# A change to a kernel

A Trainium2 kernel in raw Bass. Each change is traced through the code before it is run; then its result is given, and at the end why.

## The inputs

From the reference program:

~~~python
D_MODEL = 1024
BATCH = 1
SEQ = 512
DEPTH = 1
D_CONV = 1024
CONV_K = 31
D_RNN = 1280
LRU_HEADS = 16
LRU_BLOCK = D_RNN // LRU_HEADS
LRU_CONV_K = 4
LRU_C = 8.0
D_FF = ((int(math.ceil(8 * D_MODEL / 3)) + 255) // 256) * 256
IN_SPLITS = (2 * D_CONV, D_RNN, D_RNN, D_MODEL, D_MODEL)
D_IN = sum(IN_SPLITS)
EPS = 1e-6
D_FF_2 = 2816
N_MOD = 9
GLA_HEADS = 4
GLA_DK = D_MODEL // 2
GLA_DV = D_MODEL
GLA_HK = GLA_DK // GLA_HEADS
GLA_HV = GLA_DV // GLA_HEADS
GLA_RANK = 16
GLA_TAU = 16.0
GLA_CHUNK = 64
FOX_HEADS = 16
FOX_HD = D_MODEL // FOX_HEADS
FOX_W = FOX_HEADS * FOX_HD
Q_BLOCK = 128
SPLITS = (GLA_DK, GLA_DK, GLA_DV, GLA_RANK, GLA_DV, FOX_W, FOX_W, FOX_W, FOX_HEADS, D_MODEL, D_MODEL)
IN_COLS = 2 * GLA_DK + 2 * GLA_DV + GLA_RANK + 3 * FOX_W + FOX_HEADS + 2 * D_MODEL
_drawn_inputs = setup_inputs
def setup_inputs(seed=0):
    out = dict(first_inputs(seed))
    for name, value in second_inputs(seed + 1).items():
        if name != "x":
            out[name + "_2"] = value
    return out
def setup_inputs(seed=0):
    import zlib
    import numpy as np
    out = dict(_drawn_inputs(seed))
    spreads = {}
    factors = {'norm1_g': 4.742,
     'b_in': 2.683,
     'conv_dw_b': 10.443,
     'conv_ln_g': 28.54,
     'conv_ln_b': 29.64,
     'conv_b_out': 20.989,
     'lru_conv_b': 3.307,
     'lru_ba': 29.467,
     'lru_bx': 25.29,
     'norm2_g': 11.569,
     'norm_f_g': 2.668,
     'g_post_2': 3.064,
     'b_a_2': 4.912,
     'b_f_2': 52.408,
     'g_gla_2': 64.879,
     'w_pb_2': 4.3}
    for name, (base, spread) in spreads.items():
        noise = np.random.default_rng([zlib.crc32(name.encode()), seed]).standard_normal(out[name].shape)
        drawn = base * np.exp(spread * noise) if base else spread * noise
        out[name] = __import__('jax').numpy.asarray(drawn.astype(out[name].dtype))
    for name, factor in factors.items():
        out[name] = (out[name] * factor).astype(out[name].dtype)
    return out
~~~

## The kernel

This version passes the check below. Parts that the changes do not touch are left out, as marked.

~~~python
from contextlib import ExitStack
import concourse.bass as bass
from concourse import mybir
F32 = mybir.dt.float32
F32R = mybir.dt.float32r
I32 = mybir.dt.int32
U8 = mybir.dt.uint8
ACT = mybir.ActivationFunctionType
ALU = mybir.AluOpType
AX_X = mybir.AxisListType.X
ds = bass.ds
P = 128
T = 512
D = 1024
KD = D // P
# ... lines 16 to 21 left out
PAD, LPAD = TAPS - 1, LTAPS - 1
EPS = 1e-6
GLA_HEADS, GLA_V = 4, 256
# ... lines 25 to 29 left out
SOME = 4 * P
# ... lines 31 to 45 left out
    p, t, panels, tiles = plan["rv"]
    plan["gab"] = (p + 8, t + 4, panels, tiles)
    return plan, total
PER_TURN = {"rv": (16, 2), "gab": (16, 2)}
def per_turn(name):
    return PER_TURN.get(name, (8, 1))
PLAN, NPANELS = make_plan()
LIES = [("win", 0, 72, 0), ("gates0", 0, 10, 104), ("ga", 0, 16, 72), ("gates1", 0, 10, 122), ("gb", 0, 16, 88),
        ("lruo", 0, 20, 140), ("convo", 0, 8, 114), ("convo", 8, 8, 132)]
X_FINAL = 3 * KD
COLS = {}
NCOLS = 0
for _n, _c in [("norm1_g", 8), ("b_in", 52), ("conv_dw_w", TAPS * 8), ("conv_dw_b", 8), ("conv_ln_g", 8),
               ("conv_ln_b", 8), ("conv_b_out", 8), ("lru_conv_w", LTAPS * 10), ("lru_conv_b", 10),
               ("lru_ba", 10), ("lru_bx", 10), ("lru_lambda", 10), ("norm2_g", 8), ("norm_f_g", 8),
               ("c_2", 8), ("b_ada_2", 72), ("g_pre_2", 24), ("g_post_2", 24), ("b_a_2", 4), ("g_gla_2", 8),
               ("b_f_2", 1)]:
    COLS[_n] = (NCOLS, _c)
    NCOLS += _c
FILL_A = {n: 8 * i for i, n in enumerate(["h1", "u2", "hf1", "hf2", "hmix2", "ob", "hf3"])}
FILL_B = {}
_b = 0
for _n, _c in [("xb", 10), ("yb", 10), ("mix", 8), ("ffn1a", FA), ("ffn1b", FB), ("ffn2a", FA), ("ffn2b", FB), ("oa", 8),
               ("merged", 8), ("ffn3a", FA), ("ffn3b", FB)]:
    FILL_B[_n] = _b
# ... lines 71 to 79 stand in the diff
    GLA_EXP += [f"ef{_l}", f"es{_l}"]
GLA_EXP += ["eo", "ao"] + [f"sq{_n}" for _n in range(4)] + [f"on{_n}" for _n in range(4)]
GLA_MM = [f"m{_l}" for _l in range(8)] + ["o0", "o1", "pv0", "pv1"]
GLA_CP = ["ms"] + [f"c{_l}" for _l in range(8)] + ["ao"]
def build(nc, stream, ada, xT, cols_d, consts_d, masks_d, wa2_d, out, spill_ga, spill_gb, spill_rv):
    ctx = ExitStack()
    with ctx:
        def sb(name, shape, dt=F32):
            return ctx.enter_context(nc.sbuf_tensor(name, shape, dt))
        def sem(name):
            return ctx.enter_context(nc.semaphore(name))
        raw = sb("raw", [P, RING, SOME])
        whi = sb("whi", [P, SRING, SOME], F32R)
        wlo = sb("wlo", [P, SRING, SOME], F32R)
        a_hi = sb("a_hi", [P, KD, T], F32R)
        a_lo = sb("a_lo", [P, KD, T], F32R)
        b_hi = sb("b_hi", [P, FA, T], F32R)
        b_lo = sb("b_lo", [P, FA, T], F32R)
        U_ST, X_ST = PAD + T, LPAD + T
        XR0 = (KD + 1) * U_ST
        X0 = XR0 + (KR + 1) * X_ST
        S0 = X0 + KR * T
        G_END = S0 + 9 * T
        G = sb("G", [P, G_END])
        sq = sb("sq", [P, 2, T])
# ... lines 105 to 118 left out
        def col(name, k):
            at, n = COLS[name]
            return cols[:, at + k:at + k + 1] if isinstance(k, int) else cols[:, ds(k + at, 1)]
        def tiles(at, n):
            return G[:, at:at + n * T].rearrange("p (n t) -> p n t", t=T)
        X = tiles(X0, KD)
        U = G[:, 0:XR0].rearrange("p (n t) -> p n t", t=U_ST)
        XR = G[:, XR0:X0].rearrange("p (n t) -> p n t", t=X_ST)
# ... lines 127 to 138 left out
        VA = G[:, 12 * T:20 * T].rearrange("p (n t) -> p n t", t=D)
# ... lines 140 to 148 left out
        ONH = G[:, 0:8 * T].rearrange("p (h t e) -> p h t e", h=GLA_HEADS, e=GLA_V)
        R2 = G[:, B0:B0 + 8 * T].rearrange("p (n t) -> p n t", t=D)
        VB = VA
# ... lines 152 to 157 left out
        ROWS, FROWS = [slice(0, 64), slice(64, 128)], [slice(64, 96), slice(32, 64)]
# ... lines 159 to 165 left out
        bank = [ctx.enter_context(nc.psum_tensor(f"bank{i}", [P, T], F32)) for i in range(6)]
        pair = ctx.enter_context(nc.psum_tensor("bank6", [P, 2 * T], F32))
# ... lines 168 to 196 left out
        stage_out = [sem("stage_out0"), sem("stage_out1")]
        conv_done = sem("conv_done")
        centred = sem("centred")
        u_silu = sem("u_silu")
        ix_done = sem("ix_done")
        decay = sem("decay")
        var_ready = sem("var_ready")
        root = sem("root")
        lru_done = sem("lru_done")
        first_taps = sem("first_taps")
        lam_e, silc = sem("lam_e"), sem("silc")
        ada_landed = [sem(f"ada_landed{i}") for i in range(ADA_SLOTS)]
        ada_used = sem("ada_used")
        ada_psum = sem("ada_psum")
        out_done = sem("out_done")
        low_out = sem("low_out")
        la_psum, la_z, la_ln = sem("la_psum"), sem("la_z"), sem("la_ln")
        gla_in = sem("gla_in")
        gla_first, gla_exp_first = sem("gla_first"), sem("gla_exp_first")
        gla_exp = sem("gla_exp")
        gla_mm = sem("gla_mm")
        gla_cp = sem("gla_cp")
        fox_nf, fox_s, fox_m, fox_p, fox_t, fox_pt, fox_o, fox_out = (
            sem(f"fox_{n}") for n in ("nf", "s", "m", "p", "t", "pt", "o", "out"))
        ob_t = sem("ob_t")
# ... lines 222 to 228 stand in the diff
        class Steps:
            def __init__(self, eng, s):
                self.eng, self.s, self.n, self.i, self.per = eng, s, 0, None, 0
            def next(self, ins):
                self.n += 1
                ins.then_inc(self.s, 1)
                self.eng.wait_ge(self.s, self.n if self.i is None else self.i * self.per + self.n)
            def behind(self, ins):
                self.n += 1
                ins.then_inc(self.s, 1)
                self.eng.wait_ge(self.s, self.n - 1 if self.i is None else self.i * self.per + self.n - 1)
            def all(self):
                self.eng.wait_ge(self.s, self.n if self.i is None else self.i * self.per + self.n)
            def begin(self, i, per):
                self.i, self.per, self.at = i, per, self.n
            def end(self, turns):
                assert self.n - self.at == self.per, (self.n - self.at, self.per)
                self.n += self.per * (turns - 1)
                self.i = None
        def wait_used(eng, name, i, s):
            eng.wait_ge(used, i * per_turn(name)[0] + (PLAN[name][0] + s + 1 + SRING))
        def wait_evac(eng, name, i, j):
            t = PLAN[name][1] + j
            eng.wait_ge(evac[t % 4], i * per_turn(name)[1] + (t // 4 + 2))
        def bank_of(name, j):
# ... lines 254 to 258 left out
        def _(sp):
            def load(base, i, s, at=0):
                p = base + s
                sp.wait_ge(lo_done, i * 8 + (p + 1))
                src = stream[p + at] if isinstance(i, int) else stream[ds(i * 8 + (p + at), 1)].rearrange("a p c -> p (a c)")
                sp.dma_start(raw[:, p % RING, :], src).then_inc(raw_landed[p % RING], 16)
            def load_run(base, n, at=0):
                whole = n // 8 * 8 if n >= 16 else 0
                if whole:
                    with sp.Fori(0, whole // 8) as i:
                        for s in range(8):
                            load(base, i, s, at)
                for s in range(whole, n):
                    load(base + s, 0, 0, at)
# ... lines 273 to 297 left out
        def _(pool):
# ... lines 299 to 323 left out
            at = 0
            for norm, stage, K in (("n1", "win", 0), ("n2", "mix", KD), ("post1", "dn2b", FB), ("pre2", "qka", 0),
                                   ("post2", "wout", KD),
                                   ("pre3", "gu3a", 0), ("post3", "dn3b", FB)):
                if K:
                    for k in range(1, KD - 1):
                        to = min(PLAN[stage][0] + ((k + 1) * K - 1) // 4 + 1 + AHEAD, NPANELS)
                        low_run(at, to)
                        add_up(NORM[norm], k)
                        at = to
                else:
                    to = PLAN[stage][0] + (AHEAD if at else 0)
                    low_run(at, to)
                    if norm != "n1":
                        add_pairs(NORM[norm])
                    at = to
                if stage == "win":
                    for k, to in zip(range(1, KD - 1), (32, 42, 52, 62, PLAN["ga"][0] + 6, PLAN["gb"][0] - 5)):
                        low_run(at, to)
                        at = to
# ... lines 344 to 348 left out
            low_run(at, NPANELS)
        @block.scalar
        def _(act):
# ... lines 352 to 388 left out
            def gates_turn(name, i, begun=0):
                for pr in range(2):
# ... lines 391 to 393 left out
                    act.activation(SIL[:, pr, :], bank_of(name, 2 * pr)[:, :], ACT.Silu)\
# ... lines 395 to 426 left out
            act.activation(small[:, 7, 0:8], cols[:, COLS["c_2"][0]:COLS["c_2"][0] + 8], ACT.Silu).then_inc(silc, 1)
# ... lines 428 to 519 left out
                if j < 3:
                    tick("ga", 1, 5 + j, 1)
            lru_gates(1)
            lru_decay(1, (0, 1))
            tick("gb", 0, 0, 1)
            lru_decay(1, (2, 3))
            tick("gb", 0, 1, 1)
            lru_decay(1, (4,))
            tick("gb", 0, 2, 2)
            lru_root(1)
            tick("gb", 0, 4, 1)
            for j in range(4):
                second_gate(0, j)
                if j < 3:
                    tick("gb", 0, 5 + j, 1)
            tick("gb", 1, 0, 5)
            for j in range(4):
                second_gate(1, j)
                if j < 3:
                    tick("gb", 1, 5 + j, 1)
            for s in range(k_panels(KR, KD)):
                tick("lruo", 0, s, 1)
                if s == 1:
                    for j in range(2):
                        act.wait_ge(stage_out[j], 16 * KD // 2)
# ... lines 545 to 555 stand in the diff
                if m < KD:
                    tick("convo", 0, 2 * m)
                if m:
                    act.wait_ge(b_val, m)
                    act.activation(b_hi[:, m - 1, :], tmp[:, (m - 1) % 2, :], ACT.Copy).then_inc(b_hi_w, 1)
            for m in range(KD):
                tick("mix", 0, 2 * m)
                wait_evac(act, "mix", 0, m)
                square(NORM["n2"], m, X[:, m, :])
            round_a("hf1", 16, name="gu1a")
            ffn(1, NORM["nf"])
            round_a("hf2", 24, lambda k: mods[:, k:k + 1], "gu2a")
            ffn(2, NORM["post1"])
            for k in range(KD):
                act.wait_ge(x_ready, KD + k + 1)
                pair_square(k, X[:, k, :])
            round_a("hmix2", 32, lambda k: mods[:, 24 + k:25 + k], "qka")
            for t in range(8):
                wide_tick("qka", t // 4, t % 4, 4 if t == 0 else 0)
                wait_used(act, "qka", t // 4, 4 + t % 4)
                act.activation(QK[:, t % 4 * 2 + t // 4, :], bank_of("qka", t)[:, :], ACT.Copy,
                               scale=float(P) ** -0.5 if t < 4 else 1.0).then_inc(evac_of("qka", t), 1)
            act.dma_start(wa2, wa2_d).then_inc(ld_w2, 16)
            tick("low", 0, 0)
            wait_used(act, "low", 0, 1)
# ... lines 581 to 591 left out
            for i in range(2):
                for s in range(8):
                    tick("va", i, s, 1)
                    if i == 0 and s < GLA_HEADS:
                        act.wait_ge(la_psum, s + 1)
                        act.activation(LA[:, s, :], bank[4 + s][:, :], ACT.Identity, bias=col("b_a_2", s)).then_inc(la_z, 1)
                    if i == 0 and s == 4:
                        act.wait_ge(la_z, GLA_HEADS)
# ... lines 600 to 606 left out
                for t in range(4):
                    act.activation(VA[:, t, i * SOME:(i + 1) * SOME], bank_of("va", t)[:, :], ACT.Copy)\
# ... lines 609 to 622 left out
            with act.Fori(0, GLA_HEADS) as i:
                tick("rv", i, 0)
                def wait_in(what):
                    act.wait_ge(gla_in, i * len(GLA_IN) + (GLA_IN.index(what) + 2))
# ... lines 627 to 636 left out
                for label in GLA_EXP:
# ... lines 638 to 644 left out
                    elif kind == "eo":
                        keep_rows(4)
                        wait_in("do")
                        ins = act.activation(E2[0], E2[0], ACT.Exp, scale=1 / TAU)
                    elif kind == "ao":
                        keep_rows(5)
                        keep_rows(6)
                        tick("rv", i, 14)
                        wait_mm("o1")
                        ins = act.activation(AO[:, 3 * P:6 * P], bank[7][:, 0:3 * P], ACT.Copy)
                    else:
                        out_ps = bank[4 + arg // 2][:, arg % 2 * GLA_V:(arg % 2 + 1) * GLA_V]
                        if kind == "sq":
                            wait_mm(f"pv{arg // 2}")
                            ins = act.activation(ON[:, arg, :], out_ps, ACT.Square, accum_out=small[:, 5, arg:arg + 1])
                        else:
                            wait_in("y")
                            ins = act.activation(ONH[:, ds(i, 1), arg, :].rearrange("p a e -> p (a e)"), out_ps, ACT.Copy,
                                                 scale=small[:, 6, arg:arg + 1])
                    ins.then_inc(gla_exp, 1)
                    if kind == "ao":
                        first_exps(i + 1)
                        keep_rows(7)
                    if kind == "es":
                        if arg in (5, 6):
                            keep_rows(2 * arg - 10)
                            keep_rows(2 * arg - 9)
                        tick("rv", i, 2 * arg - 2)
            for j in range(2):
# ... lines 674 to 683 stand in the diff
                for e in range(2):
                    ins = act.activation(to[ROWS[e], e, :], bank_of("qkb", j)[ROWS[e], :], ACT.Copy,
                                         scale=1.0 if j % 2 else FOX_HD ** -0.5)
                ins.then_inc(evac_of("qkb", j), 1)
            def fox_exp(u):
                n = (u % 4 + 1) * P
                act.wait_ge(fox_m, u + 1)
                act.wait_ge(fox_t, u + 1)
                act.activation(PR[:, u % 2, 0:n], bank[6 + u % 2][:, 0:n], ACT.Exp,
                               bias=small[:, 6, u % 4:u % 4 + 1], accum_out=small[:, 5, u % 4:u % 4 + 1])\
# ... lines 694 to 708 stand in the diff
                    tick("qkb", 0, 5 + m // 2, 1)
                if m == 5:
                    keep_qk(2)
            for u in range(UNITS + 1):
                if 2 <= u < UNITS:
                    fox_exp(u)
                if u:
                    w = u - 1
                    n = (w % 4 + 1) * P
                    act.wait_ge(fox_t, w + 3)
                    act.wait_ge(fox_o, w + 1)
                    act.activation(PT[:, w % 2, 0:n], bank[4 + w % 2][:, 0:n], ACT.Copy).then_inc(fox_pt, 1)
                if u == 1:
                    keep_qk(3)
                if u < UNITS - 16:
                    if u % 2 == 0:
                        tick("qkb", 0, 8 + u // 2, 1)
                elif u < UNITS and u % 4 < 3:
                    v = u - (UNITS - 16)
                    tick("pa", 0, 3 * (v // 4) + v % 4, 1)
                if u > 8 and u % 8 in (1, 3) and u // 8 < 7:
                    keep_qk(2 * (u // 8 + 1) + u % 8 // 2)
            act.wait_ge(fox_o, UNITS + 2)
            act.dma_start(GA2[:, :, :], spill_rv[:, 2 * KD:3 * KD, :]).then_inc(ld_ga, 16)
            act.dma_start(GB2[:, 4:8, :], spill_rv[:, 3 * KD:3 * KD + 4, :]).then_inc(ld_gb, 16)
# ... lines 734 to 761 left out
        def _(pe):
# ... lines 763 to 857 left out
            def broadcast(n, src=small[:, 1, 0:4], dst=BCAST, warm=0):
                keep_warm(warm)
                pe.wait_ge(st_ready, n)
                for j in range(4):
                    mm = pe.matmul(dst[:, j * P:(j + 1) * P], src[:, j:j + 1].to_broadcast([P, P]), ident,
# ... lines 863 to 901 left out
            sum_pairs(0, "n1")
            broadcast(1, warm=8)
            keep_warm(10)
            wide_stage("win", OPA, opa, FILL_A["h1"], 9)
            def lru_gates(half):
                name = f"gates{half}"
                for o in range(10):
                    m = o // 2
                    ks = [k for k in (m - 1, m, m + 1) if 0 <= k < 5]
                    bank_free(name, 0, o)
                    pe.wait_ge(opb, FILL_B["xb"] + 5 * half + ks[-1] + 1)
                    panel(name, 0, o, [5 * half + k for k in ks], bank_of(name, o)[:, :], OPB, True, True,
                          q0=ks[0] - m + 1)
            lru_gates(0)
            for i in range(2):
                wide_turn("ga", i, OPA, opa, FILL_A["h1"])
            lru_gates(1)
            for i in range(2):
                wide_turn("gb", i, OPA, opa, FILL_A["h1"])
            def statistics(p):
                if p == 3:
                    pe.wait_ge(conv_added, KD - 2)
                    sum_tile(0, SQ_ACC, None)
                    pe.wait_ge(conv_done, KD)
                    sum_tile(KD - 1, U[:, KD - 1, PAD:U_ST], mean_summed)
# ... lines 927 to 936 stand in the diff
            for m in range(KD):
                tile8("convo", 0, m, OPA, opa, FILL_A["u2"], m == 0)
            for m in range(KD):
                tile8("mix", 0, m, OPB, opb, FILL_B["mix"], m == 0)
            sum_up(NORM["n2"])
            broadcast(4, warm=8)
            keep_warm(10)
            ffn(1, NORM["nf"], True, FILL_A["hf1"])
            broadcast(5, src=small[:, 5, 0:4], warm=18)
            broadcast(6, src=small[:, 4, 0:4], dst=bank[6])
            keep_warm(6)
            ffn(2, NORM["post1"], False, FILL_A["hf2"])
            broadcast(7, warm=8)
            keep_warm(26)
            sum_pairs(1, "pre2")
            broadcast(8, warm=8)
            keep_warm(10)
            def row_panel(name, i, k, ops):
                hi, lo = ops
                p = PLAN[name][0] + k
                pe.wait_ge(lo_done, i * per_turn(name)[0] + (p + 1 + RING))
                for j in range(4):
                    if k == 0:
                        bank_free(name, i, j)
                    c = slice(j * P, (j + 1) * P)
# ... lines 962 to 973 left out
            for h in range(GLA_HEADS):
# ... lines 975 to 979 left out
            pe.wait_ge(la_z, GLA_HEADS)
            with pe.Fori(0, GLA_HEADS) as i:
                def wait_in(what):
                    pe.wait_ge(gla_in, i * len(GLA_IN) + (GLA_IN.index(what) + 2))
# ... lines 984 to 991 left out
                def wait_exp(what):
                    pe.wait_ge(gla_exp, i * len(GLA_EXP) + (GLA_EXP.index(what) + 2))
# ... lines 994 to 1027 left out
                        mm = pe.matmul(out_ps, a, VA[:, j, ds(i * GLA_V, GLA_V)], start=j == 0, stop=j == t)
                    if t % 2:
                        mm.then_inc(gla_mm, 1)
            def scores(u):
                h, t = u // 4, u % 4
                n = (t + 1) * P
                q, k = QH[h // 2 % 2][:, h % 2, :], KH[h // 2 % 2][:, h % 2, :]
                s_ps = bank[6 + u % 2][:, 0:n]
                pe.wait_ge(fox_p, u + 1)
                if t == 0:
                    pe.wait_ge(fox_nf, h + 1)
                    wait_evac(pe, "qkb", 0, h // 2 * 2)
                    wait_evac(pe, "qkb", 0, h // 2 * 2 + 1)
                pe.matmul(s_ps, q[:, t * P:(t + 1) * P], k[:, 0:n], start=True, stop=True).then_inc(fox_s, 1)
            def qk_half(q):
                j, k = q // 4, 2 * (q % 4)
                if k == 0:
                    bank_free("qkb", 0, j)
                panel("qkb", 0, q // 2, (k, k + 1), bank_of("qkb", j)[:, :], OPA, k == 0, k == 6, q0=k % 4,
                      done=q % 2 == 1)
            def pa_panel(p):
                if p % 2 == 0:
                    bank_free("pa", 0, p // 2)
                half = p % 2
                panel("pa", 0, p, range(4 * half, 4 * half + 4), bank_of("pa", p // 2)[:, :], OPB, half == 0, half == 1)
# ... lines 1053 to 1070 stand in the diff
            for u in range(UNITS):
                h, t = u // 4, u % 4
                pe.wait_ge(fox_p, u + 3)
                if u < 2:
                    pe.wait_ge(b_val, 2 * KD - 1 + u)
                pe.wait_ge(fox_out, u + 1)
                for j in range(t + 1):
                    c = slice(j * P, (j + 1) * P)
                    mm = pe.transpose(bank[4 + u % 2][:, c], PR[:, u % 2, c], ident)
                mm.then_inc(fox_t, 1)
                if u < UNITS - 2:
                    scores(u + 2)
                if u < UNITS - 16:
                    qk_half(16 + u)
                elif u % 4 < 3:
                    if u == UNITS - 16:
                        pe.wait_ge(opb, FILL_B["oa"] + KD)
                    pa_panel(3 * ((u - (UNITS - 16)) // 4) + u % 4)
                pe.wait_ge(fox_pt, u + 3)
                for j in range(t + 1):
                    mm = pe.matmul(bank[4 + u % 2][:, 0:FOX_HD], PT[:, u % 2, j * P:(j + 1) * P],
                                   VB[:, j, h * FOX_HD:(h + 1) * FOX_HD], start=j == 0, stop=j == t)
                mm.then_inc(fox_o, 1)
            pe.wait_ge(fox_out, UNITS + 2)
            for m in range(KD):
# ... lines 1096 to 1114 left out
        def _(dve):
# ... lines 1116 to 1122 left out
            def rsqrt(value, n, scale, out=None):
# ... lines 1124 to 1132 left out
                ins = dve.scalar_tensor_tensor(out=y, in0=a, scalar=1.875, in1=y, op0=ALU.add, op1=ALU.mult)
# ... lines 1134 to 1143 left out
            def lo_a(fill, k, shift=None):
                dve.wait_ge(a_hi_w, FILL_A[fill] + k + 1)
                if shift is None:
                    ins = dve.tensor_tensor(a_lo[:, k, :], tmp[:, k % 2, :], a_hi[:, k, :].bitcast(F32), ALU.subtract)
                else:
                    ins = dve.scalar_tensor_tensor(out=a_lo[:, k, :], in0=tmp[:, k % 2, :], scalar=shift(k),
# ... lines 1150 to 1161 left out
            def ada_block(i, mod0, s):
# ... lines 1163 to 1167 left out
                else:
                    ins = dve.scalar_tensor_tensor(out=ADA_SUM if s == 7 else ADA_ACC, in0=ADA[:, slot, :], scalar=c,
# ... lines 1170 to 1172 left out
            def gate_pair(name, i, pr, at):
                wait_evac(dve, name, i, 2 * pr)
                wait_used(dve, name, i, 5 + 2 * pr)
                dve.wait_ge(opb, i * 2 + (at + pr - 1))
                dve.tensor_tensor(tmp[:, pr, :], SIL[:, pr, :], bank_of(name, 2 * pr + 1)[:, :], ALU.mult)\
                   .then_inc(evac_of(name, 2 * pr + 1), 1)
                dve.wait_ge(b_hi_w, i * 2 + (at + pr + 1))
# ... lines 1180 to 1192 left out
            def ffn(n, with_ada):
                for half, K in (("a", FA), ("b", FB)):
# ... lines 1195 to 1197 left out
                    at = FILL_B[f"ffn{n}{half}"]
                    mod0 = 0 if half == "a" else 6
                    if ada_turns:
# ... lines 1201 to 1204 left out
                        def ada_turn(i, first):
                            for s in range(6):
                                ada_block(i, mod0, s)
                            gate_pair(name, i, 0, at)
# ... lines 1209 to 1212 left out
                            gate_pair(name, i, 1, at)
# ... lines 1214 to 1219 left out
                    if turns > ada_turns:
                        with dve.Fori(ada_turns, turns) as i:
                            for pr in range(2):
                                gate_pair(name, i, pr, at)
                    filled["b"] = at + K
# ... lines 1225 to 1278 left out
            def conv_taps(m, lo, hi):
                dst = U[:, m, PAD:U_ST]
                even, odd = conv_banks(m)
                for k in range(lo, hi):
# ... lines 1283 to 1292 left out
                    else:
                        ins = dve.scalar_tensor_tensor(out=tmp[:, 0, :] if k == TAPS - 2 else acc, in0=src, scalar=wk,
                                                       in1=acc, op0=ALU.mult, op1=ALU.add)
                    own.behind(ins)
                    if k == TAPS - 1:
                        own.all()
                        dve.tensor_tensor(dst, even, tmp[:, 0, :], ALU.add).then_inc(conv_done, 1)
# ... lines 1300 to 1313 left out
            def lru_conv(m):
                wait_evac(dve, "win", 0, 16 + m)
                dst, acc = XR[:, m, LPAD:X_ST], bank[4 + m % 2][:, :]
                for k in range(LTAPS):
# ... lines 1318 to 1320 left out
                    else:
                        ins = dve.scalar_tensor_tensor(out=dst if k == LTAPS - 1 else acc, in0=src,
# ... lines 1323 to 1325 left out
                dve.tensor_copy(b_hi[:, m, :], dst).then_inc(b_hi_w, 1)
                dve.wait_ge(b_hi_w, m + 1)
                dve.tensor_tensor(b_lo[:, m, :], dst, b_hi[:, m, :].bitcast(F32), ALU.subtract).then_inc(opb, 1)
# ... lines 1329 to 1441 left out
            def residual(b):
                for k in range(KD + 1):
                    if k < KD:
                        ins = dve.scalar_tensor_tensor(out=Y[:, k, :], in0=Y[:, k, :], scalar=derived[:, 3 + b, k:k + 1],
# ... lines 1446 to 1467 left out
            for s, n in ((gla_exp, 1), (gla_mm, 1), (rows_out[0], 16), (rows_out[1], 16)):
                dve.memset(small[:, 4, 0:1], 0.0).then_inc(s, n)
                dve.wait_ge(s, n)
            for h in range(GLA_HEADS):
# ... lines 1472 to 1482 left out
            for e in range(2):
                at = FROWS[e].start
                own.next(dve.tensor_tensor(small[FROWS[e], 7, :], ident[FROWS[e], at:at + 16], ident[FROWS[e], at + 16:at + 32],
                                           ALU.add))
            def begin_head(i):
                for n, ins in enumerate((
# ... lines 1489 to 1491 left out
                        lambda: below(1))):
# ... lines 1493 to 1496 left out
            def below(l):
                m = P >> l
                b = blocks(BC, l)
                return dve.tensor_tensor(blocks(E2[l % 2], l), b, b[:, :, m - 1:m].to_broadcast([P, T // (2 * m), 2 * m]),
                                         ALU.subtract)
            begin_head(0)
            with dve.Fori(0, GLA_HEADS) as i:
                made, copied = [0], [0]
                def give(label, ins):
                    assert GLA_IN[made[0]] == label, (GLA_IN[made[0]], label)
                    made[0] += 1
                    ins.then_inc(gla_in, 1)
                    dve.wait_ge(gla_in, i * len(GLA_IN) + (made[0] + 1))
                def copy(label, ins):
                    assert GLA_CP[copied[0]] == label, (GLA_CP[copied[0]], label)
                    copied[0] += 1
                    ins.then_inc(gla_cp, 1)
                    dve.wait_ge(gla_cp, i * len(GLA_CP) + (copied[0] + 1))
                def wait_exp(what):
                    dve.wait_ge(gla_exp, i * len(GLA_EXP) + (GLA_EXP.index(what) + 2))
                def wait_mm(what):
                    dve.wait_ge(gla_mm, i * len(GLA_MM) + (GLA_MM.index(what) + 2))
                q_h = QK[:, ds(i * 2, 1), :].rearrange("p a t -> p (a t)")
                k_h = QK[:, ds(i * 2 + 1, 1), :].rearrange("p a t -> p (a t)")
                def level(l):
                    wait_mm(f"m{l}")
                    dve.memset(small[:, 4, 1:2], 0.0)
                    copy(f"c{l}", dve.copy_predicated(
                        AD.rearrange("p (c t) -> p c t", t=P),
# ... lines 1526 to 1533 stand in the diff
                        dve.wait_ge(gla_exp_first, i * len(GLA_EXP_FIRST) + 2)
                    else:
                        wait_exp(f"ef{l}")
                    give(f"k{l}", dve.tensor_tensor(blocks(KQ, l)[:, :, 0:m], blocks(k_h, l)[:, :, 0:m],
                                                    blocks(E2[l % 2], l)[:, :, 0:m], ALU.mult))
                    if l == 1:
                        dve.wait_ge(gla_exp_first, i * len(GLA_EXP_FIRST) + 3)
                    else:
# ... lines 1542 to 1547 stand in the diff
                        b = BC.rearrange("p (n m) -> p n m", m=P)
                        give("do", dve.tensor_tensor(E2[0].rearrange("p (n m) -> p n m", m=P),
                                                     b[:, :, P - 1:P].to_broadcast([P, 4, P]), b, ALU.subtract))
                    if l < 7:
                        level(l)
                for n, (at, c) in enumerate(((0, 1), (3, 2), (5, 3))):
                    give(f"x{n}", dve.tensor_tensor(QX[:, at * P:(at + 1) * P], q_h[:, c * P:(c + 1) * P],
                                                    EB[:, c * P:(c + 1) * P], ALU.mult))
                for n, (at, src, c) in enumerate(((4, 5, 2), (1, 3, 1), (2, 4, 1))):
                    give(f"x{n + 3}", dve.tensor_scalar(QX[:, at * P:(at + 1) * P], QX[:, src * P:(src + 1) * P],
                                                        EB[:, (c + 1) * P - 1:(c + 1) * P], None, ALU.mult))
                wait_exp("eo")
                wait_mm("m7")
                give("kd", dve.tensor_tensor(KQ[:, 0:3 * P], k_h[:, 0:3 * P], E2[0][:, 0:3 * P], ALU.mult))
                level(7)
                begin_head(i + 1)
                wait_mm("o0")
                copy("ao", dve.tensor_copy(AO[:, 0:3 * P], bank[6][:, 0:3 * P]))
                wait_exp("sq3")
                own.begin(i, RSQRT_STEPS)
                rsqrt(small[:, 5, 0:4], 4, 1.0 / GLA_V)
                own.end(GLA_HEADS)
                give("y", dve.tensor_copy(small[:, 6, 0:4], small[:, 1, 0:4]))
                assert made[0] == len(GLA_IN) and copied[0] == len(GLA_CP)
            def forget_sums(h):
                if h >= 4:
                    dve.wait_ge(fox_s, 4 * (h - 3))
                rows = FROWS[h % 2]
                dve.tensor_scalar(KH[h // 2 % 2][rows, h % 2, :], FHL[rows, :].bitcast(F32),
                                  small[rows, 7, h:h + 1], None, ALU.mult).then_inc(fox_nf, 1)
            def beside_heads(pair):
                q, k = QH[pair], KH[pair]
                for e in range(2):
                    empty = slice(96, 128) if e == 0 else slice(0, 32)
                    dve.memset(q[FROWS[e], e, :], 1.0)
                    dve.memset(q[empty, e, :], 0.0)
                    dve.memset(k[empty, e, :], 0.0)
            def maximum(u):
                t = u % 4
                s_ps = bank[6 + u % 2]
                dve.wait_ge(fox_s, u + 1)
                own.next(dve.tensor_tensor(s_ps[:, t * P:(t + 1) * P], s_ps[:, t * P:(t + 1) * P], tri, ALU.add))
                dve.tensor_reduce(small[:, 6, t:t + 1], s_ps[:, 0:(t + 1) * P], AX_X, ALU.max, negate=True)\
                   .then_inc(fox_m, 1)
            def keep_pa(m):
                wait_used(dve, "pa", 0, 2 * m + 1)
                dve.tensor_copy(pa_out(m), bank_of("pa", m)[:, :]).then_inc(evac_of("pa", m), 1)
# ... lines 1595 to 1611 stand in the diff
                if m < KD:
                    dve.wait_ge(oa_t, m + 1)
                    if m >= 2:
                        dve.wait_ge(opb, FILL_B["oa"] + m - 1)
                    dve.tensor_scalar(tmp[:, m % 2, :], bank[4 + m % 2][:, :], col("g_gla_2", m), None, ALU.mult)\
                       .then_inc(b_val, 1)
                if m:
# ... lines 1619 to 1629 stand in the diff
                own.next(dve.reciprocal(small[:, 1, u % 2:u % 2 + 1], small[:, 5, t:t + 1]))
                dve.tensor_scalar(OB[:, t, h * FOX_HD:(h + 1) * FOX_HD], bank[4 + u % 2][:, 0:FOX_HD],
                                  small[:, 1, u % 2:u % 2 + 1], None, ALU.mult).then_inc(fox_out, 1)
                if u in beside:
                    keep_pa(beside.index(u))
            for m in range(KD):
                dve.wait_ge(a_hi_w, FILL_A["ob"] + m + 1)
                dve.tensor_tensor(a_lo[:, m, :], bank[6 + m % 2][:, :], a_hi[:, m, :].bitcast(F32), ALU.subtract)\
                   .then_inc(opa, 1)
                if m == 4:
                    keep_pa(6)
            keep_pa(7)
            for m in range(KD + 1):
                if m < KD:
                    dve.wait_ge(gate2, 2 * m + 2)
                    wait_evac(dve, "pa", 0, m)
                    own.next(dve.tensor_tensor(GA2[:, m, :], pa_out(m), GA2[:, m, :], ALU.mult))
                    wait_used(dve, "pb", 0, 2 * m + 1)
                    dve.wait_ge(opb, FILL_B["merged"] + m - 1)
                    dve.tensor_tensor(tmp[:, m % 2, :], bank_of("pb", m)[:, :], gb2(m), ALU.mult)\
                       .then_inc(evac_of("pb", m), 1)
                    wait_evac(dve, "pb", 0, m)
                    dve.tensor_tensor(tmp[:, m % 2, :], tmp[:, m % 2, :], GA2[:, m, :], ALU.add).then_inc(b_val, 1)
                if m:
                    dve.wait_ge(b_hi_w, FILL_B["merged"] + m)
# ... lines 1655 to 1664 left out
def lay_panels(w):
# ... lines 1666 to 1670 left out
    return t.reshape(-1, 4, P, P).transpose(0, 2, 1, 3).reshape(-1, P, SOME)
def lay_rows(w):
    K, N = w.shape
    return w.reshape(K // P, P, N // SOME, SOME).transpose(2, 0, 1, 3).reshape(-1, P, SOME)
def lay_wide(w):
    p = lay_panels(w)
    return p.reshape(-1, 4, 2, P, SOME).transpose(0, 2, 1, 3, 4).reshape(-1, P, SOME)
# ... lines 1678 to 1681 left out
def turns(a, b):
    import numpy as np
    return np.stack([a.reshape(-1, 8, P, SOME), b.reshape(-1, 8, P, SOME)], 1).reshape(-1, P, SOME)
def lay_gates(wa, wx, half):
    import numpy as np
    out = []
    for m in range(5 * half, 5 * half + 5):
        for w in (wa, wx):
# ... lines 1690 to 1696 left out
            out.append(blocks.transpose(1, 0, 2).reshape(P, SOME))
    return np.stack(out)
def kernel(**inputs):
# ... lines 1700 to 1716 left out
    at = np.cumsum([0, 512, 512, 1024, 16, 1024, 1024, 1024, 1024, 16, 1024, 1024])
    q_a, k_a, v_a, a_low, r_a, q_b, k_b, v_b, f_b, gate_a, gate_b = (w2[:, at[i]:at[i + 1]] for i in range(11))
# ... lines 1719 to 1763 left out
~~~

## The check

Each version is built for the chip and then run in the instruction-level simulator with its race detector on. The run must end, and the outputs must be finite and agree with the reference within bounds. A version can fail by a data race, a semaphore race, a deadlock, NaN or inf, wrong values, a read of memory that it has not written, or a refusal by the build. The simulator fills memory that was never written with NaN and refuses most reads of bytes that still belong to an earlier tile. The race detector takes semaphore waits and drains, with what follows from them, as order. Queue order serves between TensorE's matmuls and transposes, except in the row-tile case below; on another engine it does not order a compute instruction's write after an earlier compute instruction's read, whatever the distance. It also counts as data races, when nothing orders them, two engines on one PSUM bank and 32-partition quadrant, reads included; two matmuls from different row tiles of one tiling mode into one bank and quadrant; and two Pool instructions in which different Q7 cores both read or both write the same 16 partitions, the cores being counted from each operand's start partition. A wait on an engine's compute instruction covers its earlier compute instructions. Most reads of SBUF or PSUM bytes last written under another tensor's name are refused, padding included.

## Change 1, to the kernel above

~~~diff
--- before.py
+++ after.py
@@ -71,9 +71,9 @@
     _b += _c
 NORM = {n: i for i, n in enumerate(["n1", "ln", "n2", "nf", "post1", "pre2", "post2", "pre3", "post3"])}
 GLA_FIRST, GLA_EXP_FIRST = ["bc", "kc", "d1"], ["eb", "ef1", "es1"]
-GLA_IN = ["d2"]
+GLA_IN = []
 for _l in range(1, 8):
-    GLA_IN += [f"k{_l}", f"q{_l}"] + ([f"d{_l + 2}"] if _l < 6 else ["do"] if _l == 6 else [])
+    GLA_IN += [f"k{_l}", f"q{_l}"] + (["d2"] if _l == 1 else []) + ([f"d{_l + 2}"] if _l < 6 else ["do"] if _l == 6 else [])
 GLA_IN += [f"x{_n}" for _n in range(6)] + ["kd", "y"]
 GLA_EXP = []
 for _l in range(2, 8):
@@ -222,7 +222,7 @@
         rows_out = [sem("rows_out0"), sem("rows_out1")]
         gate2 = sem("gate2")
         f_split, ld_f = sem("f_split"), sem("ld_f")
-        ld_r, r_silu = sem("ld_r"), sem("r_silu")
+        ld_r, r_silu = [sem("ld_r0"), sem("ld_r1")], sem("r_silu")
         r_prod = sem("r_prod")
         oa_t = sem("oa_t")
         ld_v = sem("ld_v")
@@ -545,11 +545,11 @@
                     act.wait_ge(opb, FILL_B["yb"] + KR)
                     act.dma_start(GA[:, :, :], spill_ga).then_inc(ld_ga, 16)
                     act.dma_start(X[:, :, :], xT).then_inc(ld_x2, 16)
-                if s == 6:
-                    for k in range(KD):
+                if 6 <= s < 10:
+                    for k in (2 * s - 12, 2 * s - 11):
                         act.wait_ge(centred, k + 1)
                         square(NORM["ln"], k, U[:, k, PAD:U_ST])
-                for k in {10: (0,), 11: (1,), 12: (2, 3), 13: (4,), 14: (5, 6), 15: (7,)}.get(s, ()):
+                for k in {11: (0,), 12: (1,), 13: (2, 3), 14: (4,), 15: (5,), 16: (6, 7)}.get(s, ()):
                     act.wait_ge(a_val, 8 + k + 1)
                     act.activation(tmp[:, k % 2, :], tmp[:, k % 2, :], ACT.Silu, bias=col("conv_ln_b", k)).then_inc(u_silu, 1)
             for m in range(KD + 1):
@@ -674,10 +674,10 @@
                 act.wait_ge(rows_out[j], 16 * (4 * GLA_HEADS + 1))
             act.wait_ge(gla_first, (GLA_HEADS + 1) * len(GLA_FIRST))
             act.wait_ge(gla_exp_first, (GLA_HEADS + 1) * len(GLA_EXP_FIRST))
-            for dst, at, landed in ((R2, 0, ld_r), (VB, 8, ld_v)):
+            for dst, at, landed in ((R2, 0, ld_r), (VB, 8, [ld_v, ld_v])):
                 for g in range(2):
                     act.dma_start(dst[:, :, g * SOME:(g + 1) * SOME], spill_rv[:, at + 4 * g:at + 4 * g + 4, :])\
-                       .then_inc(landed, 16)
+                       .then_inc(landed[g], 16)
             def keep_qk(j):
                 wait_used(act, "qkb", 0, 2 * j + 1)
                 to = (KH if j % 2 else QH)[j // 2 % 2]
@@ -694,15 +694,20 @@
                    .then_inc(fox_p, 1)
             for j in range(2):
                 tick("qkb", 0, 2 * j)
-                keep_qk(j)
-            act.wait_ge(ld_r, 32)
-            for t in range(4):
-                act.activation(R2[:, t, :], R2[:, t, :], ACT.Silu).then_inc(r_silu, 1)
+                if j == 0:
+                    keep_qk(0)
+                act.wait_ge(ld_r[j], 16)
+                for t in range(4):
+                    v = R2[:, t, j * SOME:(j + 1) * SOME]
+                    act.activation(v, v, ACT.Silu).then_inc(r_silu, 1)
+                if j == 0:
+                    keep_qk(1)
             tick("qkb", 0, 4, 1)
-            act.wait_ge(r_prod, 2 * GLA_HEADS)
-            fox_exp(0)
-            fox_exp(1)
             for m in range(KD):
+                if m == 2:
+                    act.wait_ge(r_prod, 2 * GLA_HEADS)
+                    fox_exp(0)
+                    fox_exp(1)
                 act.wait_ge(b_val, KD + m + 1)
                 act.activation(b_hi[:, m, :], tmp[:, m % 2, :], ACT.Copy).then_inc(b_hi_w, 1)
                 if m % 2 and m < 7:
@@ -927,10 +932,10 @@
                 if p == 4:
                     pe.wait_ge(ix_done, KR)
                     broadcast(2)
-                if p == 7:
-                    for k in range(KD):
+                if 6 <= p < 10:
+                    for k in (2 * p - 12, 2 * p - 11):
                         sum_square(NORM["ln"], k)
-                if p == 8:
+                if p == 10:
                     broadcast(3)
             for m in range(KD):
                 tile_packed("lruo", m, KR, OPB, opb, FILL_B["yb"], statistics)
@@ -1053,18 +1058,20 @@
             for j in range(2):
                 tile8("qkb", 0, j, OPA, opa, fill, False)
             pe.wait_ge(gla_exp, GLA_HEADS * len(GLA_EXP) + 1)
-            scores(0)
-            scores(1)
             qk_half(8)
             qk_half(9)
-            pe.wait_ge(r_prod, 2 * GLA_HEADS)
             for m in range(KD):
+                if m % 4 == 0:
+                    pe.wait_ge(r_prod, m + 4)
                 if m >= 2:
                     pe.wait_ge(b_val, KD + m - 1)
                 for t in range(4):
                     mm = pe.transpose(bank[4 + m % 2][:, t * P:(t + 1) * P],
                                       ONH[:, m // 2, t, m % 2 * P:(m % 2 + 1) * P], ident)
                 mm.then_inc(oa_t, 1)
+                if m == 1:
+                    scores(0)
+                    scores(1)
                 if m < 6:
                     qk_half(10 + m)
             pe.wait_ge(ld_v, 32)
@@ -1526,8 +1533,6 @@
                         masks[:, l:l + 1, :].to_broadcast([P, 4, P]),
                         bank[6 + l % 2][:, :].rearrange("p (c t) -> p c t", t=P)))
                 copy("ms", dve.memset(AD, 0.0))
-                level(0)
-                give("d2", below(2))
                 for l in range(1, 8):
                     m = P >> l
                     if l == 1:
@@ -1542,6 +1547,9 @@
                         wait_exp(f"es{l}")
                     give(f"q{l}", dve.tensor_tensor(blocks(KQ, l)[:, :, m:], blocks(q_h, l)[:, :, m:],
                                                     blocks(E2[l % 2], l)[:, :, m:], ALU.mult))
+                    if l == 1:
+                        level(0)
+                        give("d2", below(2))
                     if l < 6:
                         give(f"d{l + 2}", below(l + 2))
                     elif l == 6:
@@ -1595,17 +1603,13 @@
             beside_heads(0)
             dve.wait_ge(ld_f, 48)
             forget_sums(0)
-            for t in range(4):
-                dve.wait_ge(r_silu, t + 1)
-                dve.wait_ge(gla_exp, GLA_HEADS * len(GLA_EXP) + 1)
-                for g in range(2):
+            dve.wait_ge(gla_exp, GLA_HEADS * len(GLA_EXP) + 1)
+            for g in range(2):
+                for t in range(4):
+                    dve.wait_ge(r_silu, 4 * g + t + 1)
                     v = ONH[:, 2 * g:2 * g + 2, t, :]
                     dve.tensor_tensor(v, v, R2[:, t, g * SOME:(g + 1) * SOME].rearrange("p (h e) -> p h e", h=2), ALU.mult)\
                        .then_inc(r_prod, 1)
-            dve.wait_ge(r_prod, 2 * GLA_HEADS)
-            beside_heads(1)
-            maximum(0)
-            maximum(1)
             for j in range(2):
                 dve.wait_ge(rows_out[j], 16 * (4 * GLA_HEADS + 1))
             for m in range(KD + 1):
@@ -1619,11 +1623,17 @@
                     dve.wait_ge(b_hi_w, FILL_B["oa"] + m)
                     dve.tensor_tensor(b_lo[:, m - 1, :], tmp[:, (m - 1) % 2, :], b_hi[:, m - 1, :].bitcast(F32),
                                       ALU.subtract).then_inc(opb, 1)
+                if m == 1:
+                    maximum(0)
+                    maximum(1)
             beside = [UNITS - 16 + u for u in (1, 4, 6, 9, 12, 14)]
             for u in range(UNITS):
                 h, t = u // 4, u % 4
                 if u < UNITS - 2:
                     maximum(u + 2)
+                if u == 1:
+                    dve.wait_ge(r_prod, 2 * GLA_HEADS)
+                    beside_heads(1)
                 if t == 0 and h < FOX_HEADS - 1:
                     forget_sums(h + 1)
                 dve.wait_ge(fox_o, u + 3)
~~~

### Trace

Step 1. The hunks in order.
- GLA_IN: "d2" moves from first place to just behind "q1"; the length is unchanged.
- `ld_r` becomes two semaphores; `r_silu` stays one.
- ACT, lruo turns: the eight LN squares are spread over s = 6..9, and the Silu turns move to s = 11..16.
- ACT, R2 load: half g increments `ld_r[g]`; `ld_v` still collects both halves.
- ACT, qkb start: the Silu works on half rows, the two `keep_qk` calls move, and `fox_exp(0)` and `fox_exp(1)` move to m == 2.
- PE statistics: sums at p = 6..9, `broadcast(3)` at p = 10.
- PE: `scores(0)` and `scores(1)` move behind the m = 1 transposes; the r_prod waits are split.
- DVE GLA loop: `level(0)` and d2 move behind q1.
- DVE fox: products in g-major order; `maximum(0)`, `maximum(1)` move to m == 1; `beside_heads(1)` moves to u == 1.

Step 2. Does the label order match the gives? The list is now k1, q1, d2, d3, k2, q2, d4 and so on. In the loop at l = 1 DVE gives k1, q1, runs `level(0)`, gives d2, then d3 by `below(3)`. The assert in `give` holds at every call. GLA_CP still begins "ms", "c0", and `level(0)` is still the first level copied, so the assert in `copy` holds too.

Step 3. Can the later `level(0)` hurt banks or E2? m0 is read from bank 6 and m1 goes to bank 7. m2 would reuse bank 6, but its inputs k2 and q2 are given after `level(1)`, hence after c0. `below(2)` writes E2[0], and `below(3)` writes E2[1] only after q1 read it, with the wait inside `give`. Whether m0 reads KQ, which k1 now overwrites before `wait_mm("m0")`, depends on the PE lines left out. That stays open and carries no finding.

Step 4. Do the LN squares and sums keep pace? ACT at s = 6 does tick 6 and then squares k = 0, 1; PE at p = 6 sums k = 0, 1. At s = 7 the pair is 2, 3, and at s = 9 it is 6, 7. Squares trail their own tick, so PE has the panel it needs. `broadcast(3)` at p = 10 follows the sums of p = 9, and the first Silu comes at s = 11, after tick 10 has been issued. The k lists still cover 0..7 once, in order. No cycle shows here.

Step 5. R2 halves. `act.wait_ge(ld_r[j], 16)` guards `R2[:, t, j * SOME:(j + 1) * SOME]`, which is exactly the half that DMA g = j writes, so one DMA fills each semaphore to its full 16. r_silu counts 1..4 for j = 0 and 5..8 for j = 1. DVE waits `4 * g + t + 1` and reads that same half. The counts agree.

Step 6. Now the ACT loop run by hand, with `keep_qk` beside it. `keep_qk(j)` opens with `wait_used(act, "qkb", 0, 2 * j + 1)`, so `keep_qk(0)` needs PE to have used panel 1 and `keep_qk(1)` needs panel 3.
- j = 0: `tick("qkb", 0, 0)`; `keep_qk(0)`; `act.wait_ge(ld_r[0], 16)`; four Silu; then `if j == 0: keep_qk(1)`.
- j = 1: `tick("qkb", 0, 2)`; wait `ld_r[1]`; four Silu; no `keep_qk`.
So the wait on panel 3 stands before `tick("qkb", 0, 2)`. Before the change the order was tick 0, keep 0, tick 2, keep 1.

Step 7. Which panels does a tick supply? Its definition is left out, so its calls have to show it. For qkb they are 0 and 2 with the default count, then 4 with count 1, then 5, 6, 7 at m = 1, 3, 5, then `8 + u // 2` for even u below UNITS - 16. With a default of two panels that names each panel once: 0, 1, then 2, 3, then 4, 5 and onward. The same default fits `tick("convo", 0, 2 * m)` and `tick("mix", 0, 2 * m)`, where each m takes a two-panel tile8. The rv ticks 0, 2, ..., 14 fill 16 panels per turn likewise. Panels 2 and 3 are thus supplied by the second tick only.

Step 8. Could panel 3 be used without that tick? PE takes qkb tile 1 in `tile8("qkb", 0, j, ...)` with j = 1, which consumes panels 2 and 3. PE waits on `lo_done` for a panel, as `row_panel` shows for the rv stage, and the low part is the remainder after the rounding that ACT's tick issues. ACT cannot reach tick 2, because it stands in `keep_qk(1)` at `used` for panel 3. A sequencer takes its instructions in order, so nothing later on ACT slips past the wait. PE stands in tile 1 for panel 2. The cycle is ACT waiting on PE's use of panel 3 and PE waiting on ACT's rounding of panel 2. Neither side has another source, on any schedule.

Step 9. What else stands behind it? DVE finishes g = 0 after r_silu reaches 4 and then waits for 5, which also lies behind ACT's blocked position. No engine can break the cycle from outside.

Step 10. The remaining places, as if ACT went on. PE waits r_prod 4 at m = 0 for heads 0 and 1 and 8 at m = 4 for heads 2 and 3; this matches the g-major order, since `m // 2` picks the head. `scores(0)` follows the m = 1 transposes, which need no b_val. DVE reaches `maximum(0)` at m == 1, after its wait for ACT's m = 0 copy. ACT needs fox_m only at m == 2. That chain closes.

Step 11. `beside_heads(1)` later: QH[1] and KH[1] are first read by scores(8), which waits `fox_nf` 3. That comes from `forget_sums(2)` at u = 4 on DVE, behind the memsets of u = 1. ACT's `keep_qk(2)` writes rows ROWS[e], and the memsets touch FROWS[e] and the empty rows, which are other partitions of the same e. ACT has also waited r_prod 8 by m == 2. Order holds.

Step 12. Weighing. The one fault that is certain is Step 8: ACT waits for panel 3 before it has supplied panels 2 and 3. The question about m0 and KQ is only possible, from unseen lines, and would be a race in the earlier GLA loop. The reading of `tick` as free of lead rests on its calls. The forecast is that the run hangs at the start of the qkb stage.

Verdict before the run: it deadlocks (chance of passing: 6 in 100).

### Result

The version passed the check. It also gave the right result on a Trainium2 chip.

## Why change 1 passed

A near version failed with a semaphore race:

~~~text
SemaphoreRace: Activation (I-3840) waits for semaphore $186 ld_r >= 16, which can be met by Activation (I-3826) (incremented it to 16) and also by Activation (I-3827) (incremented it to 32): on hardware the wait may pass after either.
~~~

From that version to this one:

~~~diff
--- before.py
+++ after.py
@@ -223,5 +223,5 @@
         gate2 = sem("gate2")
         f_split, ld_f = sem("f_split"), sem("ld_f")
-        ld_r, r_silu = sem("ld_r"), sem("r_silu")
+        ld_r, r_silu = [sem("ld_r0"), sem("ld_r1")], sem("r_silu")
         r_prod = sem("r_prod")
         oa_t = sem("oa_t")
@@ -675,8 +675,8 @@
             act.wait_ge(gla_first, (GLA_HEADS + 1) * len(GLA_FIRST))
             act.wait_ge(gla_exp_first, (GLA_HEADS + 1) * len(GLA_EXP_FIRST))
-            for dst, at, landed in ((R2, 0, ld_r), (VB, 8, ld_v)):
+            for dst, at, landed in ((R2, 0, ld_r), (VB, 8, [ld_v, ld_v])):
                 for g in range(2):
                     act.dma_start(dst[:, :, g * SOME:(g + 1) * SOME], spill_rv[:, at + 4 * g:at + 4 * g + 4, :])\
-                       .then_inc(landed, 16)
+                       .then_inc(landed[g], 16)
             def keep_qk(j):
                 wait_used(act, "qkb", 0, 2 * j + 1)
@@ -697,5 +697,5 @@
                 if j == 0:
                     keep_qk(0)
-                act.wait_ge(ld_r, 16 * (j + 1))
+                act.wait_ge(ld_r[j], 16)
                 for t in range(4):
                     v = R2[:, t, j * SOME:(j + 1) * SOME]
~~~

The place most easily broken is the first half's Silu, which now starts when half of R2 has landed. ACT issues two DMAs for R2, and the first `act.wait_ge(ld_r[j], 16)` must vouch for half 0 alone. With `[sem("ld_r0"), sem("ld_r1")]` and `.then_inc(landed[g], 16)`, one DMA fills each semaphore, so 16 means that this half is complete.

The near version kept one `ld_r` and waited `16 * (j + 1)`. Its message says that I-3840's wait for 16 can be met by I-3826 and also by I-3827: these are likely the two R2 loads. The DMA page of the Trainium skill gives the rule: completion is not FIFO per issuing engine, and increments of two DMAs in flight mix on a shared semaphore. Half 0 could then be read before it landed. The near version on a chip: not run.

`ld_v` is still shared, but `pe.wait_ge(ld_v, 32)` asks for the whole sum. The starting code's `act.wait_ge(ld_r, 32)` was safe in the same way.

DVE's `4 * g + t + 1` matches the r_silu order of four Silu per half. The earlier `keep_qk(1)` did not hang; the run shows that, while `tick`'s body is not printed.

The trace in hindsight. Step 5 closed the real risk correctly. Step 7 went wrong: "Panels 2 and 3 are thus supplied by the second tick only." It took a tick's index to be the panel that the tick supplies. Calls naming each panel once fit a constant lead just as well, so the list of indices could not decide this.

Step 8 built a certain cycle on that reading, Step 9 extended it, and Step 12 called it certain while admitting that the reading "rests on its calls". Step 1 also says that the two `keep_qk` calls move: `keep_qk(0)` still stands directly behind `tick("qkb", 0, 0)`, and only `keep_qk(1)` moves, as the orders in Step 6 show.

Printed code pointed to a lead. Pool runs `low_run(at, to)` up to panel `PLAN[stage][0] + ((k + 1) * K - 1) // 4 + 1 + AHEAD` (at most `NPANELS`) before `add_up`, and up to `PLAN[stage][0] + (AHEAD if at else 0)` before `add_pairs`, so panels are likely prepared past the one in use, though the value of `AHEAD` is not printed. This does not give the size of ACT's lead, but it was enough to deny certainty. The passing run refutes the cycle; that tick 0 or earlier ticks had already supplied panels 2 and 3 is likely, not shown.

To carry over. When a wait for two DMAs is split so that work starts after the first, check that each DMA has its own semaphore; a shared one is sound only for a wait on the full sum, or where the other DMA's increment is ordered after the wait or after the increments that the wait counts. Do not infer a hang from a prefetch helper's call indices alone when other code shows panels prepared ahead.
